# Hybrid trunk: RWKV recurrence, two attention kinds, gated projection, RMS norms

A Trainium2 kernel in Tile, and a series of changes to it. Each change is traced through the code, then its result is given.

The kernel normalises 1024 tokens, transposes them on TensorE into `hh` and `hl` (a high and a low part), and projects from these with three matmuls per contraction tile. Inside `rctx` it runs three pairs of RWKV heads in chunks of 64 tokens, and sends q, k and v for the attention tiles to DRAM tiles `qd`, `kd` and `vd`. Inside `actx`, `load_tile` brings one tile of two heads back, `weights` forms stick-breaking or softmax weights, and `attend` multiplies them with v and the gate into `y`. Inside `octx`, `y` is split into `yh` and `yl`, multiplied by `w_out`, added to the input and normalised again. The scheduler derives semaphore waits from the reads and writes of each tile, and a slot passes on when all accessors of its tile are done.

## The inputs

The reference program's inputs, by name, type and shape:

~~~text
x: float32 [1, 1024, 1024]
norm_w: float32 [1, 1024]
w_in: float32 [1, 1024, 4229]
b_f: float32 [1, 5]
mu: float32 [1, 1280]
w0: float32 [1, 384]
w_up: float32 [1, 64, 384]
a0: float32 [1, 384]
a_up: float32 [1, 64, 384]
k_k: float32 [1, 384]
k_a: float32 [1, 384]
r_k: float32 [1, 6, 64]
ln_x_w: float32 [1, 384]
ln_x_b: float32 [1, 384]
w_out: float32 [1, 1024, 1024]
final_norm_w: float32 [1024]
~~~

## The kernel

This version passes the check below.

~~~python
import math
from contextlib import ExitStack
import concourse.bass as bass
import concourse.tile as tile
from concourse import mybir
from concourse.masks import make_identity
from concourse._compat import with_exitstack
F32 = mybir.dt.float32
F32R = mybir.dt.float32r
BF16 = mybir.dt.bfloat16
I32 = mybir.dt.int32
AF = mybir.ActivationFunctionType
ALU = mybir.AluOpType
PSUM = bass.MemoryType.PSUM
DRAM = bass.MemoryType.DRAM
P = 128
S = 1024
D = 1024
KT = D // P
HD = 64
D_A, D_B, D_C = 384, 320, 320
NORM_EPS = 1e-6
GN_EPS = 64e-5
C = 64
NCH = S // C
QDEC = math.exp(-0.5)
NEG = -1.0e30
C_QB, C_KB, C_VB = 1280, 1600, 1920
C_QC, C_KC, C_VC = 2240, 2560, 2880
C_F, C_G = 3200, 3205
Y_TILES = [
    [(0, 128)], [(128, 128)], [(256, 128)],
    [(384, 128)], [(512, 128)], [(704, 128)], [(832, 128)],
    [(640, 64), (960, 64)],
]
ATT = {3: (("b", 0), ("b", 1)), 4: (("b", 2), ("b", 3)),
       5: (("c", 0), ("c", 1)), 6: (("c", 2), ("c", 3)),
       7: (("b", 4), ("c", 4))}
ATT_ORDER = [3, 4, 7, 5, 6]
def head_cols(which, kind, h):
    base = {"q": (C_QB, C_QC), "k": (C_KB, C_KC), "v": (C_VB, C_VC)}[which]
    return (base[0] if kind == "b" else base[1]) + h * HD
def pieces(cols):
    out = []
    for s, n in cols:
        if out and out[-1][0] + out[-1][1] == s:
            out[-1] = (out[-1][0], out[-1][1] + n)
        else:
            out.append((s, n))
    return out
def raw(ap):
    return ap.bitcast(F32)
@with_exitstack
def hybrid_trunk(ctx, tc, x, norm_w, w_in, b_f, mu, w0, w_up, a0, a_up, k_k, k_a,
                 r_k, ln_x_w, ln_x_b, w_out, final_norm_w, out, dbg=None):
    nc = tc.nc
    x2, out2 = x[0], out[0]
    dbg = dbg or {}
    cst = ctx.enter_context(tc.tile_pool(name="cst", bufs=1))
    hp = ctx.enter_context(tc.tile_pool(name="hp", bufs=1))
    wp = ctx.enter_context(tc.tile_pool(name="wp", bufs=2))
    yp = ctx.enter_context(tc.tile_pool(name="yp", bufs=1))
    stg = ctx.enter_context(tc.tile_pool(name="stg", bufs=2))
    dr = ctx.enter_context(tc.tile_pool(name="dr", bufs=1, space=DRAM))
    pj = ctx.enter_context(tc.tile_pool(name="pj", bufs=2, space=PSUM))
    ident = cst.tile([P, P], F32, name="ident")
    make_identity(nc, ident)
    identb = cst.tile([P, P], BF16, name="identb")
    nc.vector.tensor_copy(identb[:], ident[:])
    mtmp = cst.tile([P, P], F32, name="mtmp")
    amask = {}
    for kind, op_base in (("b", 0), ("c", 1)):
        nc.gpsimd.memset(mtmp[:], 0.0)
        nc.gpsimd.affine_select(out=mtmp[:], in_=mtmp[:], compare_op=ALU.is_gt,
                                fill=NEG, base=op_base, pattern=[[-1, P]],
                                channel_multiplier=1)
        amask[kind] = cst.tile([P, P], BF16, name=f"amask_{kind}")
        nc.vector.tensor_copy(amask[kind][:], mtmp[:])
    gmask = cst.tile([P, 2 * C], F32, name="gmask")
    nc.gpsimd.memset(gmask[:], 1.0)
    for half in range(2):
        for inc in range(2):
            g = gmask[half * C:(half + 1) * C, inc * C:(inc + 1) * C]
            nc.gpsimd.affine_select(out=g, in_=g, compare_op=ALU.is_gt, fill=0.0,
                                    base=inc, pattern=[[1, C]], channel_multiplier=-1)
    smask = cst.tile([P, NCH // 2, C + 1], F32, name="smask")
    nc.gpsimd.memset(smask[:], 1.0)
    nc.gpsimd.memset(smask[:, :, 0:1], 0.0)
    blk2 = cst.tile([P, 2], F32, name="blk2")
    blk = cst.tile([P, P], F32, name="blk")
    for t in (blk2, blk):
        nc.gpsimd.memset(t[:], 0.0)
    for h in range(2):
        nc.gpsimd.memset(blk2[h * HD:(h + 1) * HD, h:h + 1], 1.0)
        nc.gpsimd.memset(blk[h * HD:(h + 1) * HD, h * HD:(h + 1) * HD], 1.0)
    epsc = cst.tile([P, 1], F32, name="epsc")
    nc.gpsimd.memset(epsc[:], NORM_EPS)
    nsc = cst.tile([P, 3, 16], F32, name="nsc")
    def rsqrt(v, n, scr=None):
        yv, t = nsc[:, 0, :n], nsc[:, 1, :n]
        nc.vector.tensor_scalar(t.bitcast(I32), v.bitcast(I32), 1, None, ALU.logical_shift_right)
        nc.vector.tensor_scalar(yv.bitcast(I32), t.bitcast(I32), -1.0, float(0x5F3759DF),
                                ALU.mult, ALU.add)
        for it in range(4):
            nc.vector.tensor_tensor(t, yv, yv, ALU.mult)
            nc.vector.scalar_tensor_tensor(t, t, -0.5, v, ALU.mult, ALU.mult)
            nc.vector.scalar_tensor_tensor(v if it == 3 else yv, t, 1.5, yv, ALU.add, ALU.mult)
    def rstd_fast(ss, t):
        r, v, u = t[:, 0:1], t[:, 1:2], t[:, 2:3]
        nc.scalar.activation(u, ss, AF.Sqrt, bias=epsc[:], scale=1.0 / D)
        nc.vector.tensor_scalar(v, ss, 1.0 / D, NORM_EPS, ALU.mult, ALU.add)
        nc.vector.reciprocal(r, u)
        nc.vector.scalar_tensor_tensor(u, r, r, v, ALU.mult, ALU.mult)
        nc.vector.tensor_scalar(u, u, -0.5, 1.5, ALU.mult, ALU.add)
        nc.vector.tensor_tensor(r, r, u, ALU.mult)
    vrows = cst.tile([48, P], F32, name="vrows")
    nc.gpsimd.memset(vrows[:], 0.0)
    vcol = {}
    at = 0
    for name, ap, n in (("norm_w", norm_w[0], 8), ("mu", mu[0], 10), ("w0", w0[0], 3),
                        ("a0", a0[0], 3), ("k_k", k_k[0], 3), ("k_a", k_a[0], 3),
                        ("r_k", r_k[0].rearrange("h d -> (h d)"), 3),
                        ("ln_w", ln_x_w[0], 3), ("ln_b", ln_x_b[0], 3)):
        nc.scalar.dma_start(vrows[at:at + n, :], ap.rearrange("(j p) -> j p", p=P))
        vcol[name] = at
        at += n
    NV = at
    vec = cst.tile([P, NV], F32, name="vec")
    wlora = cst.tile([P, D_A], F32, name="wlora")
    nc.scalar.dma_start(wlora[0:64, :], w_up[0])
    nc.scalar.dma_start(wlora[64:128, :], a_up[0])
    bfc = cst.tile([5, 1], F32, name="bfc")
    nc.scalar.dma_start(bfc[:], b_f[0].rearrange("(a b) -> a b", b=1))
    def col(name, j):
        return vec[:, vcol[name] + j:vcol[name] + j + 1]
    hh = [hp.tile([P, S], F32R, name=f"hh{k}") for k in range(KT)]
    hl = [hp.tile([P, S], F32R, name=f"hl{k}") for k in range(KT)]
    with tc.tile_pool(name="xs", bufs=4) as xsp, \
            tc.tile_pool(name="px", bufs=2, space=PSUM) as px:
        vps = px.tile([P, 512], F32, name="vps", tag="px")
        nc.tensor.transpose(vps[:, :NV], vrows[:NV, :], ident[:NV, :NV])
        nc.vector.tensor_copy(vec[:], vps[:, :NV])
        for half in range(2):
            xn = []
            for i in range(4):
                tok = half * 4 + i
                xt = xsp.tile([P, D], F32, name="xt")
                nc.sync.dma_start(xt[:], x2[tok * P:(tok + 1) * P, :])
                junk = xsp.tile([P, D], F32, name="xjunk", bufs=1)
                ss = xsp.tile([P, 1], F32, name="xss")
                nc.scalar.activation(junk[:], xt[:], AF.Square, accum_out=ss[:])
                rs = xsp.tile([P, 3], F32, name="xrs")
                rstd_fast(ss[:], rs)
                nc.vector.tensor_scalar_mul(xt[:], xt[:], rs[:, 0:1])
                xn.append(xt)
            for k in range(KT):
                pt = px.tile([P, 512], F32, name="pt", tag="px")
                for i in range(4):
                    nc.tensor.transpose(pt[:, i * P:(i + 1) * P], xn[i][:, k * P:(k + 1) * P],
                                        ident[:])
                sl = slice(half * 512, half * 512 + 512)
                nc.scalar.activation(hh[k][:, sl], pt[:], AF.Copy, scale=col("norm_w", k))
                nc.vector.scalar_tensor_tensor(hl[k][:, sl], pt[:], col("norm_w", k),
                                               raw(hh[k][:, sl]), ALU.mult, ALU.subtract)
    om = cst.tile([P, 13], F32, name="om")
    nc.vector.tensor_scalar(om[:, 0:10], vec[:, vcol["mu"]:vcol["mu"] + 10], -1.0, 1.0,
                            ALU.mult, ALU.add)
    nc.vector.tensor_scalar(om[:, 10:13], vec[:, vcol["k_a"]:vcol["k_a"] + 3], -1.0, 1.0,
                            ALU.mult, ALU.add)
    wv = w_in[0].rearrange("(k p) n -> p k n", p=P)
    def load_w(src, cols):
        n = sum(c[1] for c in cols)
        wr = wp.tile([P, KT, P], F32, name="wr", tag="wr")
        at = 0
        for s, m in pieces(cols):
            nc.sync.dma_start(wr[:, :, at:at + m], src[:, :, s:s + m])
            at += m
        wh = wp.tile([P, KT, P], F32R, name="wh", tag="wh")
        wl = wp.tile([P, KT, P], F32R, name="wl", tag="wl")
        nc.scalar.copy(wh[:, :, :n], wr[:, :, :n])
        nc.gpsimd.tensor_tensor(wl[:, :, :n], wr[:, :, :n], raw(wh[:, :, :n]), ALU.subtract)
        return wh, wl
    def proj_t(cols, evac):
        n = sum(c[1] for c in cols)
        wh, wl = load_w(wv, cols)
        for half in range(2):
            sl = slice(half * 512, half * 512 + 512)
            ps = pj.tile([P, 512], F32, name="ps", tag="pj")
            for k in range(KT):
                nc.tensor.matmul(ps[:n, :], wh[:, k, :n], hh[k][:, sl], start=(k == 0), stop=False)
                nc.tensor.matmul(ps[:n, :], wh[:, k, :n], hl[k][:, sl], start=False, stop=False)
                nc.tensor.matmul(ps[:n, :], wl[:, k, :n], hh[k][:, sl], start=False,
                                 stop=(k == KT - 1))
            evac(half, ps)
    y = [yp.tile([P, S], F32, name=f"y{m}") for m in range(3)]
    qd = {m: dr.tile([2, 2, HD, S], F32, name=f"qd{m}") for m in ATT}
    kd = {m: dr.tile([2, 2, HD, S], F32, name=f"kd{m}") for m in ATT}
    vd = {m: dr.tile([S, P], F32, name=f"vd{m}") for m in ATT}
    cd = dr.tile([5, S], F32, name="cd")
    def split_evac(dst):
        def evac(half, ps):
            sl = slice(half * 512, half * 512 + 512)
            th = stg.tile([P, 512], F32R, name="th")
            tl = stg.tile([P, 512], F32R, name="tl")
            nc.scalar.copy(th[:], ps[:])
            nc.vector.tensor_tensor(tl[:], ps[:], raw(th[:]), ALU.subtract)
            for h in range(2):
                hs = slice(h * HD, (h + 1) * HD)
                nc.sync.dma_start(dst[h, 0, :, sl], raw(th[hs, :]))
                nc.sync.dma_start(dst[h, 1, :, sl], raw(tl[hs, :]))
        return evac
    def v_evac(dst):
        def evac(half, ps):
            tv = stg.tile([P, 512], F32, name="tv", bufs=1)
            nc.scalar.copy(tv[:], ps[:])
            pt = pj.tile([P, 512], F32, name="ptv", tag="pj")
            for i in range(4):
                nc.tensor.transpose(pt[:, i * P:(i + 1) * P], tv[:, i * P:(i + 1) * P], ident[:])
            tn = stg.tile([P, 512], F32, name="tn", bufs=1)
            nc.vector.tensor_copy(tn[:], pt[:])
            nc.sync.dma_start(dst[half * 512:half * 512 + 512].rearrange("(i p) c -> p i c", p=P),
                              tn[:].rearrange("p (i c) -> p i c", c=P))
        return evac
    cend = cst.tile([5, 1], F32, name="cend")
    def f_evac(half, ps):
        sl = slice(half * 512, half * 512 + 512)
        lf = stg.tile([5, 512], F32, name="lf", tag="tv", bufs=1)
        lt = stg.tile([5, 512], F32, name="lt", tag="tn", bufs=1)
        nc.vector.tensor_scalar(lf[:], ps[0:5, :], bfc[:], None, ALU.add)
        nc.scalar.activation(lt[:], lf[:], AF.Abs)
        nc.scalar.activation(lt[:], lt[:], AF.Exp, scale=-1.0)
        nc.scalar.activation(lt[:], lt[:], AF.Ln, bias=1.0)
        nc.vector.tensor_scalar_min(lf[:], lf[:], 0.0)
        nc.vector.tensor_tensor_scan(lf[:], lf[:], lt[:], 0.0 if half == 0 else cend[:],
                                     ALU.add, ALU.subtract)
        nc.vector.tensor_copy(cend[:], lf[:, 511:512])
        nc.vector.tensor_scalar_mul(lt[:], lf[:], -8.0)
        nc.sync.dma_start(cd[:, sl], lt[:])
    def qkv(m):
        cols = lambda w: [(head_cols(w, *hd), HD) for hd in ATT[m]]
        proj_t(cols("q"), split_evac(qd[m]))
        proj_t(cols("k"), split_evac(kd[m]))
        proj_t(cols("v"), v_evac(vd[m]))
    def silu_evac(m):
        def evac(half, ps):
            sl = slice(half * 512, half * 512 + 512)
            sg = stg.tile([P, 512], F32, name="sg", tag="tv", bufs=1)
            nc.scalar.activation(sg[:], ps[:], AF.Sigmoid)
            if m < 3:
                nc.gpsimd.tensor_tensor(y[m][:, sl], y[m][:, sl], sg[:], ALU.mult)
                nc.vector.tensor_tensor(y[m][:, sl], ps[:], y[m][:, sl], ALU.mult)
            else:
                nc.vector.tensor_tensor(y[m][:, sl], ps[:], sg[:], ALU.mult)
        return evac
    def gate(m):
        proj_t([(C_G + s, n) for s, n in Y_TILES[m]], silu_evac(m))
    with ExitStack() as rctx:
        rk = rctx.enter_context(tc.tile_pool(name="rk", bufs=1))
        pg = rctx.enter_context(tc.tile_pool(name="pg", bufs=2, space=PSUM))
        pc = rctx.enter_context(tc.tile_pool(name="pc", bufs=2, space=PSUM))
        pm = rctx.enter_context(tc.tile_pool(name="pm", bufs=1, space=PSUM))
        def shifted(j, dst):
            m = col("mu", j)
            carry = rk.tile([P, 1], F32, name="carry", bufs=2)
            def evac(half, ps):
                o = half * 512
                nc.scalar.activation(dst[:, o:o + 512], ps[:], AF.Copy, scale=om[:, j:j + 1])
                nc.vector.scalar_tensor_tensor(dst[:, o + 1:o + 512], ps[:, 0:511], m,
                                               dst[:, o + 1:o + 512], ALU.mult, ALU.add)
                if half == 0:
                    nc.vector.tensor_scalar_mul(carry[:], ps[:, 511:512], m)
                else:
                    nc.vector.tensor_tensor(dst[:, o:o + 1], dst[:, o:o + 1], carry[:], ALU.add)
            proj_t([(j * P, P)], evac)
        lo = rk.tile([P, S], F32, name="lo")
        shifted(9, lo[:])
        nc.scalar.activation(lo[0:64, :], lo[0:64, :], AF.Tanh)
        flat = lambda t: t[:].rearrange("p c t -> p (c t)")[:, 0:S]
        c3 = lambda ap: ap.rearrange("p (c t) -> p c t", t=C)
        def head_rsqrt(src, dst, op0, s0, op1, s1):
            ps = pm.tile([P, 512], F32, name="ps", tag="pm", bufs=1)
            for j in range(KT):
                nc.tensor.matmul(ps[:, j:16:8], src[:, j * P:(j + 1) * P], blk2[:],
                                 start=True, stop=True)
            hv = rk.tile([P, 16], F32, name="hv", bufs=2)
            nc.vector.tensor_scalar(hv[:], ps[:, 0:16], s0, s1, op0, op1)
            rsqrt(hv[:], 16)
            ps = pm.tile([P, 512], F32, name="ps", tag="pm", bufs=1)
            nc.tensor.transpose(ps[0:16, 0:P], hv[:], ident[:])
            ht = rk.tile([16, P], F32, name="ht", bufs=1)
            nc.vector.tensor_copy(ht[:], ps[0:16, 0:P])
            nc.sync.dma_start(dst[:], ht[:])
        def head_bcast(dst, src):
            for h in range(2):
                nc.sync.dma_start(
                    dst[h * HD:(h + 1) * HD],
                    src[h * 8:h * 8 + 8].rearrange("j p -> (j p)").unsqueeze(0)
                    .to_broadcast([HD, S]))
        def rwkv_pair(p):
            big = lambda name, **kw: rk.tile([P, S], F32, name=name, **kw)
            xr, xk = big("xr"), big("xk")
            xv = rk.tile([P, C + S + C], F32, name="xv")
            nc.gpsimd.memset(xv[:, 0:C], 0.0)
            nc.gpsimd.memset(xv[:, C + S:], 0.0)
            v_ = xv[:, C:C + S]
            shifted(3 + p, xk[:])
            sq = big("sq")
            nc.scalar.activation(sq[:], xk[:], AF.Square, scale=col("k_k", p))
            n2d = dr.tile([16, P], F32, name=f"n2d{p}")
            head_rsqrt(sq, n2d, ALU.max, 1e-24, ALU.mult, 1.0)
            kn = inv = sq
            head_bcast(inv[:], n2d)
            nc.vector.scalar_tensor_tensor(kn[:], xk[:], col("k_k", p), inv[:], ALU.mult, ALU.mult)
            L = rk.tile([P, NCH, C + 1], F32, name="L")
            nc.gpsimd.memset(L[:, :, 0:1], 0.0)
            A = big("A")
            for half in range(2):
                sl = slice(half * 512, half * 512 + 512)
                ps = pm.tile([P, 512], F32, name="ps", tag="pm", bufs=1)
                nc.tensor.matmul(ps[:], wlora[0:64, p * P:(p + 1) * P], lo[0:64, sl],
                                 start=True, stop=True)
                nc.scalar.activation(L[:, half * 8:half * 8 + 8, 1:], c3(ps[:]), AF.Sigmoid,
                                     bias=col("w0", p))
                ps = pm.tile([P, 512], F32, name="ps", tag="pm", bufs=1)
                nc.tensor.matmul(ps[:], wlora[64:128, p * P:(p + 1) * P], lo[64:128, sl],
                                 start=True, stop=True)
                nc.scalar.activation(A[:, sl], ps[:], AF.Sigmoid, bias=col("a0", p))
            for half in range(2):
                Lf = L[:, 8 * half:8 * half + 8].rearrange("p c t -> p (c t)")
                nc.vector.tensor_tensor_scan(Lf, smask[:].rearrange("p c t -> p (c t)"), Lf, 0.0,
                                             ALU.mult, ALU.add)
            fdec = rk.tile([P, NCH], F32, name="fdec", bufs=2)
            nc.vector.tensor_tensor(fdec[:, 0:NCH - 1], L[:, 0:NCH - 1, C], L[:, 0:NCH - 1, C // 2],
                                    ALU.subtract)
            nc.vector.tensor_tensor(fdec[:, 0:NCH - 1], fdec[:, 0:NCH - 1], L[:, 1:NCH, C // 2],
                                    ALU.add)
            Lm = rk.tile([P, NCH], F32, name="Lm")
            nc.vector.tensor_copy(Lm[:], L[:, :, C // 2])
            nc.vector.tensor_tensor(L[:], L[:], Lm[:].unsqueeze(2).to_broadcast([P, NCH, C + 1]),
                                    ALU.subtract)
            E1 = rk.tile([P, NCH, C + 1], F32, name="E1")
            nc.scalar.activation(E1[:], L[:], AF.Exp, scale=-QDEC)
            nc.scalar.activation(L[:], L[:], AF.Exp, scale=QDEC)
            E2 = L
            nc.scalar.activation(fdec[:, 0:NCH - 1], fdec[:, 0:NCH - 1], AF.Exp, scale=-QDEC)
            shifted(p, xr[:])
            shifted(6 + p, v_)
            k2 = xk
            ka = A
            t2 = big("t2")
            nc.vector.tensor_scalar(t2[:], A[:], col("k_a", p), om[:, 10 + p:11 + p],
                                    ALU.mult, ALU.add)
            nc.vector.tensor_tensor(ka[:], kn[:], A[:], ALU.mult)
            nc.vector.tensor_tensor(k2[:], xk[:], t2[:], ALU.mult)
            rkk = t2
            nc.gpsimd.tensor_tensor(rkk[:], k2[:], xr[:], ALU.mult)
            AR = rk.tile([P, NCH, 2, C], F32, name="AR")
            BK = rk.tile([P, NCH, 2, C], F32, name="BK")
            kn = sq
            nc.vector.scalar_tensor_tensor(AR[:, :, 0, :], c3(kn[:]), -1.0, E1[:, :, 0:C],
                                           ALU.mult, ALU.mult)
            nc.vector.tensor_tensor(AR[:, :, 1, :], c3(xr[:]), E1[:, :, 1:], ALU.mult)
            for h in range(2):
                hs = slice(h * HD, (h + 1) * HD)
                nc.vector.tensor_tensor(BK[hs, :, h, :], c3(ka[:])[hs], E2[hs, :, 1:], ALU.mult)
                nc.vector.tensor_tensor(BK[hs, :, 1 - h, :], c3(k2[:])[hs], E2[hs, :, 1:], ALU.mult)
            rkb = rk.tile([P, P], F32, name="rkb")
            nc.vector.tensor_scalar_mul(rkb[:], blk[:], col("r_k", p))
            BV = y[p]
            for half in range(2):
                sl = slice(half * 512, half * 512 + 512)
                ps = pm.tile([P, 512], F32, name="ps", tag="pm", bufs=1)
                nc.tensor.matmul(ps[:], rkb[:], rkk[:, sl], start=True, stop=True)
                nc.vector.tensor_tensor(BV[:, sl], ps[:], v_[:, sl], ALU.mult)
            UV = rk.tile([P, NCH, 2, C], F32, name="UV")
            for g in range(5):
                ws = list(range(4 * g, min(4 * g + 4, NCH + 1)))
                ps = pm.tile([P, 512], F32, name="ps", tag="pm", bufs=1)
                for i, w in enumerate(ws):
                    nc.tensor.transpose(ps[:, i * P:(i + 1) * P], xv[:, w * C:w * C + P], ident[:])
                pv4 = ps[:].rearrange("p (w c) -> p w c", c=P)
                ev = [w for w in ws if w < NCH]
                if ev:
                    nc.scalar.copy(UV[64:128, ev[0]:ev[-1] + 1, 0, :], pv4[64:128, 0:len(ev), 0:C])
                od = [w for w in ws if w > 0]
                o0 = od[0] - ws[0]
                nc.scalar.copy(UV[0:64, od[0] - 1:od[-1], 1, :],
                               pv4[0:64, o0:o0 + len(od), C:2 * C])
            vm = rk.tile([P, NCH], F32, name="vm")
            for hs, sl in ((slice(64, 128), 0), (slice(0, 64), 1)):
                nc.vector.tensor_reduce(vm[hs, :], UV[hs, :, sl, :], axis=mybir.AxisListType.X,
                                        op=ALU.add)
                nc.vector.tensor_scalar_mul(vm[hs, :], vm[hs, :], 1.0 / HD)
                nc.gpsimd.tensor_tensor(UV[hs, :, sl, :], UV[hs, :, sl, :],
                                        vm[hs, :].unsqueeze(2).to_broadcast([HD, NCH, C]),
                                        ALU.subtract)
            GA = rk.tile([P, NCH, 2, C], F32, name="GA")
            GR = rk.tile([P, NCH, 2, C], F32, name="GR")
            for g in range(NCH // 4):
                for h in range(2):
                    hs = slice(h * HD, (h + 1) * HD)
                    ps = pg.tile([P, 512], F32, name="ps", tag="pg")
                    for i in range(4):
                        c = 4 * g + i
                        nc.tensor.matmul(ps[:, i * P:(i + 1) * P],
                                         BK[hs, c].rearrange("p a t -> p (a t)"),
                                         AR[hs, c].rearrange("p a t -> p (a t)"),
                                         start=True, stop=True)
                    p4 = ps[:].rearrange("p (c i t) -> p c i t", i=2, t=C)
                    for i, G in enumerate((GA, GR)):
                        nc.vector.tensor_tensor(
                            G[:, 4 * g:4 * g + 4, h, :], p4[:, :, i, :],
                            gmask[:, i * C:(i + 1) * C].unsqueeze(1).to_broadcast([P, 4, C]),
                            ALU.mult)
            BKn = BK[:].rearrange("p c a t -> p c (a t)")
            for g in range(NCH // 4):
                ps = pm.tile([P, 512], F32, name="ps", tag="pm", bufs=1)
                for i in range(4):
                    nc.tensor.transpose(ps[:, i * P:(i + 1) * P],
                                        BK[:, 4 * g + i].rearrange("p a t -> p (a t)"), ident[:])
                nc.scalar.copy(BKn[:, 4 * g:4 * g + 4, :].rearrange("p c k -> p (c k)"), ps[:])
            Z = rk.tile([P, NCH, C], F32, name="Z")
            for g in range(2):
                ps = pg.tile([P, 8, C], F32, name="ps", tag="pg")
                for i in range(8):
                    c = 8 * g + i
                    for h in range(2):
                        ks = slice(64, 128) if h == 0 else slice(0, 64)
                        nc.tensor.matmul(ps[h * HD:(h + 1) * HD, i, :], GA[ks, c, h, :],
                                         UV[ks, c, h, :], start=True, stop=True)
                nc.scalar.copy(Z[:, 8 * g:8 * g + 8, :], ps[:])
            H32 = C // 2
            dTi = dr.tile([2, 2, NCH, H32, H32], F32, name=f"dTi{p}")
            dTo = dr.tile([2, 2, NCH, H32, H32], F32, name=f"dTo{p}")
            dTt = dr.tile([2, NCH, H32, H32], F32, name=f"dTt{p}")
            LT = flat(E1)[0:64].rearrange("p (j t) -> p j t", t=H32)
            LT2 = flat(L)[0:64].rearrange("p (j t) -> p j t", t=H32)
            for g in range(2):
                gs = slice(8 * g, 8 * g + 8)
                for b in range(2):
                    for h in range(2):
                        r0 = h * HD + b * H32
                        nc.sync.dma_start(dTi[b, h, gs].rearrange("c j t -> j c t"),
                                          GA[r0:r0 + H32, gs, h, b * H32:(b + 1) * H32])
            nc.sync.dma_start(LT, dTi[:].rearrange("b h c j t -> (b h c) j t"))
            nc.vector.memset(flat(E1)[0:64, 0:H32 * H32:H32 + 1], 1.0)
            for s in range(1, H32 - 1):
                n = H32 - 1 - s
                tmp = LT2[:, 0:s, 0:n]
                nc.vector.tensor_tensor(tmp, LT[:, 0:s, s:s + 1].to_broadcast([64, s, n]),
                                        LT[:, s:s + 1, s + 1:].to_broadcast([64, s, n]), ALU.mult)
                nc.vector.tensor_tensor(LT[:, 0:s, s + 1:], LT[:, 0:s, s + 1:], tmp, ALU.add)
            nc.sync.dma_start(dTo[:].rearrange("b h c j t -> (b h c) j t"), LT)
            nc.scalar.copy(LT2[0:32].rearrange("p t j -> p j t"), LT[0:32])
            nc.sync.dma_start(dTt[:].rearrange("h c t j -> (h c) t j"), LT2[0:32])
            T1 = A[:, 0:NCH * H32].rearrange("p (c t) -> p c t", t=H32)
            for h in range(2):
                nc.sync.dma_start(T1[h * HD:h * HD + H32], dTt[h].rearrange("c t j -> t c j"))
                for b in (1, 0):
                    r0 = h * HD + b * H32
                    nc.sync.dma_start(GA[r0:r0 + H32, :, h, b * H32:(b + 1) * H32],
                                      dTo[b, h].rearrange("c j t -> j c t"))
            q1 = pg.tile([P, NCH, H32], F32, name="q1", tag="pg")
            for c in range(NCH):
                for h in range(2):
                    r0 = h * HD
                    nc.tensor.matmul(q1[r0 + H32:r0 + C, c, :], GA[r0:r0 + H32, c, h, H32:],
                                     T1[r0:r0 + H32, c, :], start=True, stop=True)
            for h in range(2):
                r0 = h * HD + H32
                nc.scalar.copy(T1[r0:r0 + H32], q1[r0:r0 + H32])
            q2 = pg.tile([P, NCH, H32], F32, name="q2", tag="pg")
            for c in range(NCH):
                for h in range(2):
                    r0 = h * HD
                    nc.tensor.matmul(q2[r0:r0 + H32, c, :], T1[r0 + H32:r0 + C, c, :],
                                     GA[r0 + H32:r0 + C, c, h, H32:], start=True, stop=True)
            for h in range(2):
                r0 = h * HD
                nc.scalar.copy(GA[r0:r0 + H32, :, h, H32:], q2[r0:r0 + H32])
            st = None
            yt = None
            Y = big("Y")[:]
            Y2 = Z[:].rearrange("p c t -> p (c t)")
            for c in range(NCH):
                if c == 0:
                    X = Z[:, 0, :]
                else:
                    px_ = pc.tile([P, C], F32, name="px_", tag="pc")
                    for h in range(2):
                        hs = slice(h * HD, (h + 1) * HD)
                        nc.tensor.matmul(px_[hs, :], AR[hs, c, 0, :], st[hs, :], start=True, stop=True)
                    Xt = rk.tile([P, C], F32, name="Xt", bufs=2)
                    nc.vector.tensor_tensor(Xt[:], px_[:], Z[:, c, :], ALU.add)
                    X = Xt[:]
                pu = pc.tile([P, C], F32, name="pu", tag="pc")
                for h in range(2):
                    hs = slice(h * HD, (h + 1) * HD)
                    nc.tensor.matmul(pu[hs, :], GA[hs, c, h, :], X[hs], start=True, stop=True)
                nc.vector.tensor_copy(UV[0:64, c, 0, :], pu[0:64, :])
                nc.scalar.copy(UV[64:128, c, 1, :], pu[64:128, :])
                if c < NCH - 1:
                    pst = pc.tile([P, C], F32, name="pst", tag="pc")
                    for h in range(2):
                        hs = slice(h * HD, (h + 1) * HD)
                        nc.tensor.matmul(pst[hs, :], BKn[:, c, hs], UV[:, c, h, :],
                                         start=True, stop=True)
                    sn = rk.tile([P, C], F32, name="sn", bufs=3)
                    if c == 0:
                        nc.vector.tensor_scalar_mul(sn[:], pst[:], fdec[:, c:c + 1])
                    else:
                        nc.vector.scalar_tensor_tensor(sn[:], pst[:], fdec[:, c:c + 1], fst[:],
                                                       ALU.mult, ALU.add)
                if c % 8 == 0:
                    yt = pm.tile([P, 8, C], F32, name="yt", tag="py", bufs=1)
                for h in range(2):
                    hs = slice(h * HD, (h + 1) * HD)
                    if c > 0:
                        nc.tensor.matmul(yt[hs, c % 8, :], st[hs, :], AR[hs, c, 1, :],
                                         start=True, stop=False)
                    nc.tensor.matmul(yt[hs, c % 8, :], UV[:, c, h, :], GR[:, c, h, :],
                                     start=(c == 0), stop=True)
                if c < NCH - 1:
                    st = sn
                    if c < NCH - 2:
                        fst = rk.tile([P, C], F32, name="fst", bufs=2)
                        nc.vector.tensor_scalar_mul(fst[:], sn[:], fdec[:, c + 1:c + 2])
                if c % 8 == 7:
                    sl = slice((c - 7) * C, (c + 1) * C)
                    yf = yt[:].rearrange("p c t -> p (c t)")
                    nc.scalar.copy(Y[:, sl], yf)
                    nc.scalar.activation(Y2[:, sl], yf, AF.Square)
            gvd = dr.tile([16, P], F32, name=f"gvd{p}")
            head_rsqrt(Y2, gvd, ALU.mult, 1.0 / HD, ALU.add, GN_EPS)
            GI = UV[:].rearrange("p c h t -> p (c h t)")[:, 0:S]
            head_bcast(GI, gvd)
            nc.vector.scalar_tensor_tensor(Y, Y, col("ln_w", p), GI, ALU.mult, ALU.mult)
            nc.vector.scalar_tensor_tensor(y[p][:], Y, col("ln_b", p), BV[:], ALU.add, ALU.add)
        rwkv_pair(0)
        qkv(ATT_ORDER[0])
        rwkv_pair(1)
        qkv(ATT_ORDER[1])
        gate(0)
        rwkv_pair(2)
        gate(1)
        for m in ATT_ORDER[2:]:
            qkv(m)
        proj_t([(C_F, 5)], f_evac)
    yp2 = ctx.enter_context(tc.tile_pool(name="yp2", bufs=1))
    y += [yp2.tile([P, S], F32, name=f"y{m}") for m in range(3, 8)]
    with ExitStack() as actx:
        ap_ = actx.enter_context(tc.tile_pool(name="att", bufs=1))
        pz = actx.enter_context(tc.tile_pool(name="pz", bufs=3, space=PSUM))
        pt_ = actx.enter_context(tc.tile_pool(name="ptr", bufs=2, space=PSUM))
        pv = actx.enter_context(tc.tile_pool(name="pv", bufs=1, space=PSUM))
        turn = [0]
        def load_tile(m):
            QS = ap_.tile([P, 2, 2, S], F32R, name="QS")
            KS = ap_.tile([P, 2, S], F32R, name="KS")
            VS = ap_.tile([P, KT, P], F32, name="VS", bufs=2)
            for z in range(2):
                zs = slice(z * HD, (z + 1) * HD)
                nc.sync.dma_start(raw(KS[zs]), kd[m][:, z].rearrange("h c t -> c h t"))
            for hl_ in range(2):
                for z in range(2):
                    zs = slice(z * HD, (z + 1) * HD)
                    nc.sync.dma_start(raw(QS[zs, :, hl_, :]), qd[m][:, hl_].rearrange("h c t -> c h t"))
            nc.sync.dma_start(VS[:], vd[m][:].rearrange("(j p) c -> p j c", p=P))
            cb = {}
            for h, (kind, n) in enumerate(ATT[m]):
                if kind == "c":
                    cb[h] = ap_.tile([P, S + 1], F32, name="cb", tag="G", bufs=2)
                    nc.sync.dma_start(cb[h][:, 0:S], cd[n:n + 1, :].to_broadcast([P, S]))
            return QS, KS, VS, cb
        def weights(m, h, i, ld):
            QS, KS, VS, cb = ld
            kind, n = ATT[m][h]
            nk = (i + 1) * P
            wide = [(s, min(512, nk - s)) for s in range(0, nk, 512)]
            zt = []
            qs = slice(i * P, (i + 1) * P)
            for s, w in wide:
                z = pz.tile([P, 512], F32, name="z", tag="z")
                last = s + w == nk
                nc.tensor.matmul(z[:, :w], QS[:, h, 0, qs], KS[:, h, s:s + w],
                                 start=True, stop=False)
                nc.tensor.matmul(z[:, :w], QS[:, h, 1, qs], KS[:, h, s:s + w],
                                 start=False, stop=not last)
                if last:
                    nc.tensor.matmul(z[:, w - P:w], identb[:], amask[kind][:],
                                     start=False, stop=True)
                zt.append(z)
            W = ap_.tile([P, S], F32, name="W", bufs=3)
            if kind == "b":
                g = ap_.tile([P, S + 1], F32, name="g", tag="G", bufs=2)
                o = S - nk
                nc.gpsimd.memset(g[:, S:S + 1], 1.0)
                for (s, w), z in zip(wide, zt):
                    nc.scalar.activation(g[:, o + s:o + s + w], z[:, :w], AF.Sigmoid, scale=-0.125)
                    nc.scalar.activation(W[:, s:s + w], z[:, :w], AF.Sigmoid, scale=0.125)
                gr = g[:, o:S][:, ::-1]
                nc.vector.tensor_tensor_scan(gr, gr, gr, 1.0, ALU.mult, ALU.bypass)
                nc.vector.tensor_tensor(W[:, :nk], W[:, :nk], g[:, o + 1:S + 1], ALU.mult)
            else:
                mx = ap_.tile([P, 2], F32, name="mx", bufs=4)
                for a, ((s, w), z) in enumerate(zip(wide, zt)):
                    nc.vector.tensor_tensor_reduce(W[:, s:s + w], z[:, :w], cb[h][:, s:s + w],
                                                   0.125, -3.0e38, ALU.add, ALU.max,
                                                   mx[:, a:a + 1])
                nm = ap_.tile([P, 1], F32, name="nm", bufs=4)
                if len(wide) == 2:
                    nc.vector.tensor_scalar(nm[:], mx[:, 0:1], mx[:, 1:2], -1.0, ALU.max, ALU.mult)
                else:
                    nc.vector.tensor_scalar_mul(nm[:], mx[:, 0:1], -1.0)
                sm = ap_.tile([P, 1], F32, name="sm", bufs=4)
                nc.scalar.activation(W[:, :nk], W[:, :nk], AF.Exp, bias=nm[:], accum_out=sm[:])
                nc.vector.reciprocal(sm[:], sm[:])
                nc.vector.tensor_scalar_mul(W[:, :nk], W[:, :nk], sm[:])
            AT = ap_.tile([P, S], F32, name="AT", bufs=2)
            for s, w in wide:
                pt = pt_.tile([P, 512], F32, name="pt", tag="pt")
                for j in range(w // P):
                    nc.tensor.transpose(pt[:, j * P:(j + 1) * P],
                                        W[:, s + j * P:s + (j + 1) * P], ident[:])
                if kind == "c" or turn[0] % 4 == 3:
                    nc.scalar.copy(AT[:, s:s + w], pt[:, :w])
                else:
                    nc.scalar.copy(AT[:, s:s + w], pt[:, :w])
                turn[0] += 1
            return AT
        def attend(m, heads, ld):
            VS = ld[2]
            ys = slice(heads[0] * HD, (heads[-1] + 1) * HD)
            for i in range(8):
                if i % 4 == 0:
                    av = pv.tile([P, 512], F32, name="av")
                ats = [weights(m, h, i, ld) for h in heads]
                for j in range(i + 1):
                    for h, AT in zip(heads, ats):
                        hs = slice(h * HD, (h + 1) * HD)
                        nc.tensor.matmul(av[hs, (i % 4) * P:(i % 4 + 1) * P], VS[:, j, hs],
                                         AT[:, j * P:(j + 1) * P], start=(j == 0), stop=(j == i))
                if i % 4 == 3:
                    sl = slice((i - 3) * P, (i + 1) * P)
                    nc.vector.tensor_tensor(y[m][ys, sl], av[ys], y[m][ys, sl], ALU.mult)
        gate(3)
        ld = load_tile(3)
        attend(3, [0, 1], ld)
        gate(4)
        ld = load_tile(4)
        attend(4, [0, 1], ld)
        gate(7)
        gate(5)
        gate(6)
        gate(2)
        ld = load_tile(7)
        attend(7, [0], ld)
        attend(7, [1], ld)
        ld = load_tile(5)
        attend(5, [0, 1], ld)
        ld = load_tile(6)
        attend(6, [0, 1], ld)
    with ExitStack() as octx:
        op = octx.enter_context(tc.tile_pool(name="op", bufs=1))
        po = octx.enter_context(tc.tile_pool(name="po", bufs=3, space=PSUM))
        NQ = 256
        yh, yl = {5: hh[0], 6: hh[1]}, {5: hl[0], 6: hl[1]}
        for m in range(8):
            if m not in yh:
                yh[m] = op.tile([P, S], F32R, name=f"yh{m}")
                yl[m] = op.tile([P, S], F32R, name=f"yl{m}")
        for m in (0, 1, 2, 3, 4, 7, 5, 6):
            nc.scalar.copy(yh[m][:], y[m][:])
            nc.vector.tensor_tensor(yl[m][:], y[m][:], raw(yh[m][:]), ALU.subtract)
        wq = []
        for q in range(D // NQ):
            if q == 0:
                tiles = [op.tile([P, S], F32R, name=f"o{i}") for i in range(4)]
            else:
                tiles = [(hh if i < 2 else hl)[2 * q + i % 2] for i in range(4)]
            for part in range(2):
                wr = wp.tile([P, 4, NQ], F32, name="wro", tag="wr")
                for mm in range(4):
                    at = 0
                    for s, n in Y_TILES[4 * part + mm]:
                        nc.sync.dma_start(wr[at:at + n, mm, :], w_out[0][s:s + n, q * NQ:(q + 1) * NQ])
                        at += n
                fw = wr[:].rearrange("p m n -> p (m n)")
                nc.scalar.copy(tiles[part][:], fw)
                nc.gpsimd.tensor_tensor(tiles[2 + part][:], fw, raw(tiles[part][:]), ALU.subtract)
            wq.append(tiles)
        fn = wp.tile([P, D], F32, name="fn", tag="wr")
        nc.scalar.dma_start(fn[:], final_norm_w.unsqueeze(0).to_broadcast([P, D]))
        ss = op.tile([P, 8, 4], F32, name="ss")
        res = y
        for i in range(8):
            nc.scalar.dma_start(res[i][:], x2[i * P:(i + 1) * P, :])
        for q in range(D // NQ):
            tiles = wq[q]
            for i in range(8):
                ts_ = slice(i * P, (i + 1) * P)
                ps = po.tile([P, NQ], F32, name="ps")
                for m in range(8):
                    ms = slice((m % 4) * NQ, (m % 4 + 1) * NQ)
                    wh, wl = tiles[m // 4], tiles[2 + m // 4]
                    nc.tensor.matmul(ps[:], yh[m][:, ts_], wh[:, ms], start=(m == 0), stop=False)
                    nc.tensor.matmul(ps[:], yh[m][:, ts_], wl[:, ms], start=False, stop=False)
                    nc.tensor.matmul(ps[:], yl[m][:, ts_], wh[:, ms], start=False, stop=(m == 7))
                qs = slice(q * NQ, (q + 1) * NQ)
                nc.vector.tensor_tensor(res[i][:, qs], ps[:], res[i][:, qs], ALU.add)
                junk = op.tile([P, NQ], BF16, name="ojunk", bufs=2)
                nc.scalar.activation(junk[:], res[i][:, qs], AF.Square, accum_out=ss[:, i, q:q + 1])
                if q == 3:
                    r3 = op.tile([P, 4], F32, name="r3", bufs=2)
                    nc.vector.tensor_reduce(r3[:, 3:4], ss[:, i, :], axis=mybir.AxisListType.X,
                                            op=ALU.add)
                    rstd_fast(r3[:, 3:4], r3)
                    r1 = r3[:, 0:1]
                    nc.vector.scalar_tensor_tensor(res[i][:], res[i][:], r1, fn[:], ALU.mult, ALU.mult)
                    nc.sync.dma_start(out2[i * P:(i + 1) * P, :], res[i][:])
_INS = ["x", "norm_w", "w_in", "b_f", "mu", "w0", "w_up", "a0", "a_up", "k_k", "k_a", "r_k",
        "ln_x_w", "ln_x_b", "w_out", "final_norm_w"]
_OUTS = [((1, 1024, 1024), "float32")]
def kernel(**inputs):
    import numpy as _np
    import concourse.bacc as _bacc
    import concourse.tile as _tile
    from concourse import mybir as _mybir
    from concourse.bass_utils import run_bass_kernel_spmd as _run
    nc = _bacc.Bacc("TRN2", target_bir_lowering=False, num_devices=1)
    arrays, args = {}, []
    for name in _INS:
        a = _np.ascontiguousarray(inputs[name])
        arrays[f"in_{name}_dram"] = a
        args.append(nc.dram_tensor(f"in_{name}_dram", a.shape, _mybir.dt.from_np(a.dtype),
                                   kind="ExternalInput").ap())
    for i, (shape, dtype) in enumerate(_OUTS):
        dt = _mybir.dt.from_np(_np.dtype(dtype))
        args.append(nc.dram_tensor(f"out_{i}_dram", shape, dt, kind="ExternalOutput").ap())
    with _tile.TileContext(nc) as tc:
        hybrid_trunk(tc, *args)
    r = _run(nc, [arrays], core_ids=[0])
    got = tuple(r.results[0][f"out_{i}_dram"] for i in range(len(_OUTS)))
    return got[0]
~~~

## The check

Each version is built for the chip and then run in the instruction-level simulator with its race detector on. The run must end, and the outputs must be finite and agree with the reference within bounds. A version can fail by a data race (a PSUM bank conflict among them), a semaphore race, a deadlock, NaN or inf, wrong values, a read of memory that it has not written, or a refusal by the build. The simulator fills memory that was never written with NaN and refuses most reads of bytes that still belong to an earlier tile. Tile gives a tile its slot at its first write; tiles of one tag take their slots in the order in which the code first writes them, while other ready work may be reordered; a deadlock over slots is found when the kernel is built.

## Change 1, to the kernel above

~~~diff
--- before.py
+++ after.py
@@ -105,14 +105,6 @@
             nc.vector.tensor_tensor(t, yv, yv, ALU.mult)
             nc.vector.scalar_tensor_tensor(t, t, -0.5, v, ALU.mult, ALU.mult)
             nc.vector.scalar_tensor_tensor(v if it == 3 else yv, t, 1.5, yv, ALU.add, ALU.mult)
-    def rstd_fast(ss, t):
-        r, v, u = t[:, 0:1], t[:, 1:2], t[:, 2:3]
-        nc.scalar.activation(u, ss, AF.Sqrt, bias=epsc[:], scale=1.0 / D)
-        nc.vector.tensor_scalar(v, ss, 1.0 / D, NORM_EPS, ALU.mult, ALU.add)
-        nc.vector.reciprocal(r, u)
-        nc.vector.scalar_tensor_tensor(u, r, r, v, ALU.mult, ALU.mult)
-        nc.vector.tensor_scalar(u, u, -0.5, 1.5, ALU.mult, ALU.add)
-        nc.vector.tensor_tensor(r, r, u, ALU.mult)
     vrows = cst.tile([48, P], F32, name="vrows")
     nc.gpsimd.memset(vrows[:], 0.0)
     vcol = {}
@@ -149,9 +141,10 @@
                 junk = xsp.tile([P, D], F32, name="xjunk", bufs=1)
                 ss = xsp.tile([P, 1], F32, name="xss")
                 nc.scalar.activation(junk[:], xt[:], AF.Square, accum_out=ss[:])
-                rs = xsp.tile([P, 3], F32, name="xrs")
-                rstd_fast(ss[:], rs)
-                nc.vector.tensor_scalar_mul(xt[:], xt[:], rs[:, 0:1])
+                rs = xsp.tile([P, 1], F32, name="xrs")
+                nc.scalar.activation(rs[:], ss[:], AF.Sqrt, bias=epsc[:], scale=1.0 / D)
+                nc.vector.reciprocal(rs[:], rs[:])
+                nc.vector.tensor_scalar_mul(xt[:], xt[:], rs[:])
                 xn.append(xt)
             for k in range(KT):
                 pt = px.tile([P, 512], F32, name="pt", tag="px")
@@ -542,9 +535,8 @@
         qkv(ATT_ORDER[1])
         gate(0)
         rwkv_pair(2)
+        qkv(ATT_ORDER[2])
         gate(1)
-        for m in ATT_ORDER[2:]:
-            qkv(m)
         proj_t([(C_F, 5)], f_evac)
     yp2 = ctx.enter_context(tc.tile_pool(name="yp2", bufs=1))
     y += [yp2.tile([P, S], F32, name=f"y{m}") for m in range(3, 8)]
@@ -655,9 +647,11 @@
         gate(2)
         ld = load_tile(7)
         attend(7, [0], ld)
+        qkv(5)
         attend(7, [1], ld)
         ld = load_tile(5)
         attend(5, [0, 1], ld)
+        qkv(6)
         ld = load_tile(6)
         attend(6, [0, 1], ld)
     with ExitStack() as octx:
@@ -692,6 +686,7 @@
         fn = wp.tile([P, D], F32, name="fn", tag="wr")
         nc.scalar.dma_start(fn[:], final_norm_w.unsqueeze(0).to_broadcast([P, D]))
         ss = op.tile([P, 8, 4], F32, name="ss")
+        rs = op.tile([P, 8], F32, name="rs")
         res = y
         for i in range(8):
             nc.scalar.dma_start(res[i][:], x2[i * P:(i + 1) * P, :])
@@ -711,11 +706,10 @@
                 junk = op.tile([P, NQ], BF16, name="ojunk", bufs=2)
                 nc.scalar.activation(junk[:], res[i][:, qs], AF.Square, accum_out=ss[:, i, q:q + 1])
                 if q == 3:
-                    r3 = op.tile([P, 4], F32, name="r3", bufs=2)
-                    nc.vector.tensor_reduce(r3[:, 3:4], ss[:, i, :], axis=mybir.AxisListType.X,
-                                            op=ALU.add)
-                    rstd_fast(r3[:, 3:4], r3)
-                    r1 = r3[:, 0:1]
+                    r1 = rs[:, i:i + 1]
+                    nc.vector.tensor_reduce(r1, ss[:, i, :], axis=mybir.AxisListType.X, op=ALU.add)
+                    nc.scalar.activation(r1, r1, AF.Sqrt, bias=epsc[:], scale=1.0 / D)
+                    nc.vector.reciprocal(r1, r1)
                     nc.vector.scalar_tensor_tensor(res[i][:], res[i][:], r1, fn[:], ALU.mult, ALU.mult)
                     nc.sync.dma_start(out2[i * P:(i + 1) * P, :], res[i][:])
 _INS = ["x", "norm_w", "w_in", "b_f", "mu", "w0", "w_up", "a0", "a_up", "k_k", "k_a", "r_k",
~~~

The change computes both RMS norms with a plain `AF.Sqrt` and `reciprocal` instead of `rstd_fast`, and moves `qkv(5)` and `qkv(6)` from the projection phase into the attention phase. Two things are to be checked: whether `hh` and `hl` still hold the normalised input when the moved calls run and `load_tile` follows their DRAM writes, and whether `rs` without the refinement step keeps the output within bounds.

`hh` and `hl` are 16 tiles of `hp`, filled in the `xs` block. Their next writes stand in the `octx` block, where `yh[5]` is `hh[0]` and `tiles` takes `hh[2]` onwards; those copies wait for the matmuls that read the old bytes. `qkv(5)` and `qkv(6)` are traced before `octx`, so they multiply the normalised input. They draw from `wp`, `stg` and `pj`, all opened on `ctx`, while the `QS`, `KS` and `VS` of tiles 7 and 5 sit in `ap_`. PSUM holds 2 + 3 + 2 + 1 = 8 banks. `load_tile(5)` and `load_tile(6)` come after their writers, and each read of a DRAM tile waits for the writes.

`AF.Sqrt` carries `bias=epsc[:]` and `scale=1.0 / D`, and `reciprocal` inverts its result. The Trainium skill (ScalarE: Activation LUTs) measures `Sqrt` on inputs in [1, 2) at up to 58 ULP, about 7e-6 relative, against 165 ULP for the `Exp` that `weights` uses. In the tail, `r1` is column `i` of `rs`, reduced from four `ss` columns, all written by `q == 3`. Both norms stay accurate.

Verdict: it passes the check.

Result: the version passed the check.

## Change 2, on top of change 1

~~~diff
--- before.py
+++ after.py
@@ -535,8 +535,9 @@
         qkv(ATT_ORDER[1])
         gate(0)
         rwkv_pair(2)
-        qkv(ATT_ORDER[2])
         gate(1)
+        for m in ATT_ORDER[2:]:
+            qkv(m)
         proj_t([(C_F, 5)], f_evac)
     yp2 = ctx.enter_context(tc.tile_pool(name="yp2", bufs=1))
     y += [yp2.tile([P, S], F32, name=f"y{m}") for m in range(3, 8)]
~~~

The change restores the loop over `ATT_ORDER[2:]` after `gate(1)`, while the later `qkv(5)` and `qkv(6)` calls in the attention phase stay in place. Two things are to be checked: whether the second writes of `qd`, `kd` and `vd` for tiles 5 and 6 are ordered against the first writes and the `load_tile` reads, and whether `hh` and `hl` are unchanged between the two projections.

One `qkv(5)` issues 8 DMAs into `qd[5]`, 8 into `kd[5]` and 2 into `vd[5]`. The first call stands in `rctx`, the second after `attend(7, [0], ld)`, and `load_tile(5)` after `attend(7, [1], ld)`; for tile 6 the second `qkv(6)` and then `load_tile(6)` both follow `attend(5, [0, 1], ld)`. The Trainium skill (DMA: Bandwidth & Descriptors) says that a shared queue does not order two DMAs. The order here comes from the access history of each DRAM tile: the second write waits for the first, and the load waits for the second.

`hh` and `hl` are written in the `xs` block and next in `octx`, as `yh` and `yl` of tiles 5 and 6 and as the later `tiles`. Both projections lie between those points and read the same `wv`, so the second pass stores the values of the first.

Each pass takes `wr`, `wh` and `wl` from two slots apiece and `ps` and `ptv` from the two banks of `pj`, and all are released after their last readers. `qkv(7)`, now behind `gate(1)`, still precedes `load_tile(7)`.

Verdict: it passes the check.

Result: the version passed the check.

## Change 3, to the kernel above

~~~diff
--- before.py
+++ after.py
@@ -542,17 +542,16 @@
         qkv(ATT_ORDER[1])
         gate(0)
         rwkv_pair(2)
+        qkv(ATT_ORDER[2])
         gate(1)
-        for m in ATT_ORDER[2:]:
-            qkv(m)
         proj_t([(C_F, 5)], f_evac)
-    yp2 = ctx.enter_context(tc.tile_pool(name="yp2", bufs=1))
-    y += [yp2.tile([P, S], F32, name=f"y{m}") for m in range(3, 8)]
     with ExitStack() as actx:
+        yp2 = actx.enter_context(tc.tile_pool(name="yp2", bufs=1))
         ap_ = actx.enter_context(tc.tile_pool(name="att", bufs=1))
         pz = actx.enter_context(tc.tile_pool(name="pz", bufs=3, space=PSUM))
         pt_ = actx.enter_context(tc.tile_pool(name="ptr", bufs=2, space=PSUM))
         pv = actx.enter_context(tc.tile_pool(name="pv", bufs=1, space=PSUM))
+        y += [yp2.tile([P, S], F32, name=f"y{m}") for m in range(3, 8)]
         turn = [0]
         def load_tile(m):
             QS = ap_.tile([P, 2, 2, S], F32R, name="QS")
~~~

The change replaces the loop over `ATT_ORDER[2:]` with `qkv(ATT_ORDER[2])` before `gate(1)`, and opens `yp2` inside `actx` instead of `ctx`. Two things are to be checked: whether `qd`, `kd` and `vd` for tiles 5 and 6 are written before `load_tile` reads them, and whether `y[3]` to `y[7]` still own their bytes when the `octx` block reads them.

`ATT_ORDER[2]` is 7, so the `qkv` calls cover tiles 3, 4 and 7, while `load_tile(5)` and `load_tile(6)` still read their `qd`, `kd` and `vd`. That is an unwritten read, but it shows only in a run. The second place stops the build first.

`yp2` closes with `actx`, and `op` then opens on the bytes given back. Its tiles cannot be written until `y[3]` to `y[7]` are released, and a release follows the last accessor. In `octx` those tiles are copied into `yh`, reused as `res[i]`, and last read by the DMA to `out2`.

At `q == 0`, `wro` for `part` 0 and 1 takes both slots of tag `wr`. Their readers write `o0` to `o3`, which are `op` tiles and so wait for the release. The third `wro`, for `q == 1`, waits for either slot. The release waits for `res[i]` to receive `ps`, and those matmuls read `o0` through `wh`. Two slots held, none returnable: the circle is closed.

Verdict: it deadlocks.

Result: the version deadlocked.

~~~text
DeadlockException: Deadlock detected!
Tile wro_6915 (needed by I-6916, InstDMACopy from kernel.py::685) is waiting for a slot of tag 'wr' of pool 'wp' (bufs=2); all of that tag's slots are held by wro_6900, wro_6907.
If the tiles on a line above must be live at the same time, raise bufs= for their tag or give some of them another tag.
  line 739, in kernel: with _tile.TileContext(nc) as tc:
~~~

## Change 4, on top of change 1

This one passes the check and is taken as given; later changes start from it.

~~~diff
--- before.py
+++ after.py
@@ -545,6 +545,7 @@
         pz = actx.enter_context(tc.tile_pool(name="pz", bufs=3, space=PSUM))
         pt_ = actx.enter_context(tc.tile_pool(name="ptr", bufs=2, space=PSUM))
         pv = actx.enter_context(tc.tile_pool(name="pv", bufs=1, space=PSUM))
+        y += [yp2.tile([P, S], F32, name=f"y{m}") for m in range(3, 8)]
         turn = [0]
         def load_tile(m):
             QS = ap_.tile([P, 2, 2, S], F32R, name="QS")
~~~

## Change 5, on top of change 4

~~~diff
--- before.py
+++ after.py
@@ -538,9 +538,8 @@
         qkv(ATT_ORDER[2])
         gate(1)
         proj_t([(C_F, 5)], f_evac)
-    yp2 = ctx.enter_context(tc.tile_pool(name="yp2", bufs=1))
-    y += [yp2.tile([P, S], F32, name=f"y{m}") for m in range(3, 8)]
     with ExitStack() as actx:
+        yp2 = actx.enter_context(tc.tile_pool(name="yp2", bufs=1))
         ap_ = actx.enter_context(tc.tile_pool(name="att", bufs=1))
         pz = actx.enter_context(tc.tile_pool(name="pz", bufs=3, space=PSUM))
         pt_ = actx.enter_context(tc.tile_pool(name="ptr", bufs=2, space=PSUM))
@@ -659,12 +658,11 @@
         op = octx.enter_context(tc.tile_pool(name="op", bufs=1))
         po = octx.enter_context(tc.tile_pool(name="po", bufs=3, space=PSUM))
         NQ = 256
-        yh, yl = {5: hh[0], 6: hh[1]}, {5: hl[0], 6: hl[1]}
+        fn = op.tile([P, D], F32, name="fn", bufs=1)
+        nc.scalar.dma_start(fn[:], final_norm_w.unsqueeze(0).to_broadcast([P, D]))
+        yh = [op.tile([P, S], F32R, name=f"yh{m}") for m in range(8)]
+        yl = [op.tile([P, S], F32R, name=f"yl{m}") for m in range(8)]
         for m in range(8):
-            if m not in yh:
-                yh[m] = op.tile([P, S], F32R, name=f"yh{m}")
-                yl[m] = op.tile([P, S], F32R, name=f"yl{m}")
-        for m in (0, 1, 2, 3, 4, 7, 5, 6):
             nc.scalar.copy(yh[m][:], y[m][:])
             nc.vector.tensor_tensor(yl[m][:], y[m][:], raw(yh[m][:]), ALU.subtract)
         wq = []
~~~

The change opens `yp2` inside `actx`, drops the earlier `y +=`, gives all eight `yh` and `yl` pairs their own `op` tiles, and adds an early load of `fn`. Two things are to be checked: whether the enlarged `op` pool fits in SBUF beside the pools still open, and whether `y[3]` to `y[7]` remain allocated for their uses in the `octx` block.

Beside `op`, the open pools take about 7.3 KiB (`cst`), 64 (`hp`), 24 (`wp`), 12 (`yp`) and 12 (`stg`) per partition, some 119 KiB. `op` now has 16 split tiles, `o0` to `o3` and `fn` at 4 KiB each, about 85 KiB in all. The sum of 204 KiB is under the roughly 208 KiB that the Trainium skill (SBUF) calls usable. `op` lies on the bytes that `actx` gave back; the 20 KiB of `yp2` would not fit as well.

`y[3]` to `y[7]` are `yp2` tiles, but `octx` still copies them into `yh` and uses them as `res[i]` until the DMA to `out2`. Their release follows that DMA, and the `op` tiles wait for the release.

At `q == 0` two `wro` tiles fill both `wr` slots. Their readers write `o0` to `o3`, which wait. The `wro` of `q == 1` finds no slot. The release needs `res[i]` summed with `ps`, whose matmuls read `yh` and `o0`, both unwritten. Nothing in this circle can move.

Verdict: it deadlocks.

Result: the version deadlocked.

~~~text
DeadlockException: Deadlock detected!
Tile wro_7329 (needed by I-7330, InstDMACopy from kernel.py::679) is waiting for a slot of tag 'wr' of pool 'wp' (bufs=2); all of that tag's slots are held by wro_7314, wro_7321.
If the tiles on a line above must be live at the same time, raise bufs= for their tag or give some of them another tag.
  line 733, in kernel: with _tile.TileContext(nc) as tc:
~~~
